# Later hi/lo splits of two operand blocks in the Strassen-style gate/up product, with an optional ordering argument on the split helper

A Trainium2 kernel in Tile, reviewed for correctness before it was run.

## The reference

~~~python
import jax, jax.numpy as jnp
from jax import lax
import numpy as np
D_MODEL = 1024
BATCH = 1
SEQ = 1024
DEPTH = 1
DEC_BATCH = 8
DEC_SEQ = 8
PAST_LEN = 8192
PAGE_SIZE = 128
N_META = 16
D_SCONV = D_MODEL // 2
SCONV_GROUPS = 8
SCONV_WIDTH = 3
SSM_HEAD_DIM = 64
SSM_HEADS = D_MODEL // SSM_HEAD_DIM
D_SSM = SSM_HEADS * SSM_HEAD_DIM
SSM_GROUPS = 2
HEADS_PER_GROUP = SSM_HEADS // SSM_GROUPS
SSM_STATE = 128
SSM_CONV_WIDTH = 4
SSD_CHUNK = 128
D_XBC = D_SSM + 2 * SSM_GROUPS * SSM_STATE
D_MIX = D_SCONV + D_SSM
D_IN = 3 * D_SCONV + D_SSM + D_XBC + SSM_HEADS
D_FF = -(-8 * D_MODEL // (3 * 256)) * 256
EPS = 1e-6
kernel_name = "hymba_sconv_ssd_decoder_step"
def rmsnorm(x, w):
    xf = x.astype(jnp.float32)
    y = xf * lax.rsqrt(jnp.mean(xf * xf, axis=-1, keepdims=True) + EPS) * w.astype(jnp.float32)
    return y.astype(x.dtype)
def group_rmsnorm(x, w, groups, out_dtype):
    shp = x.shape
    xf = x.astype(jnp.float32).reshape(shp[:-1] + (groups, shp[-1] // groups))
    xf = xf * lax.rsqrt(jnp.mean(xf * xf, axis=-1, keepdims=True) + EPS)
    return (xf.reshape(shp) * w.astype(jnp.float32)).astype(out_dtype)
def causal_dwconv(u, buf, w):
    full = jnp.concatenate([buf.astype(u.dtype), u], axis=1)
    L = u.shape[1]
    K = w.shape[0]
    out = full[:, 0:L] * w[0]
    for i in range(1, K):
        out = out + full[:, i:i + L] * w[i]
    return out, full[:, full.shape[1] - (K - 1):]
def ssd_chunked(x, dt, A, B, C, s0, chunk):
    b, L = x.shape[:2]
    nc = L // chunk
    x = x.reshape((b, nc, chunk) + x.shape[2:])
    dt = dt.reshape((b, nc, chunk) + dt.shape[2:])
    B = B.reshape((b, nc, chunk) + B.shape[2:])
    C = C.reshape((b, nc, chunk) + C.shape[2:])
    a_cum = jnp.cumsum(dt * A, axis=2)
    xdt = x * dt[..., None]
    seg = a_cum[:, :, :, None] - a_cum[:, :, None, :]
    causal = (jnp.arange(chunk)[:, None] >= jnp.arange(chunk)[None, :])[None, None, :, :, None, None]
    decay = jnp.exp(jnp.where(causal, seg, -jnp.inf))
    cb = jnp.einsum('bclgn,bcsgn->bclsg', C, B)
    y_diag = jnp.einsum('bclsg,bclsge,bcsgep->bclgep', cb, decay, xdt)
    decay_end = jnp.exp(a_cum[:, :, -1:] - a_cum)
    chunk_states = jnp.einsum('bclgn,bclge,bclgep->bcgepn', B, decay_end, xdt)
    chunk_decay = jnp.exp(a_cum[:, :, -1])
    def step(s, inp):
        dec, st = inp
        return dec[..., None, None] * s + st, s
    s_final, s_prev = lax.scan(step, s0, (jnp.moveaxis(chunk_decay, 1, 0),
                                          jnp.moveaxis(chunk_states.astype(jnp.float32), 1, 0)))
    s_prev = jnp.moveaxis(s_prev, 0, 1)
    y_off = jnp.einsum('bclgn,bcgepn,bclge->bclgep', C, s_prev, jnp.exp(a_cum))
    y = (y_diag + y_off).reshape((b, L) + x.shape[3:])
    return y, s_final
def hybrid_layer(h, buf_sc, buf_xbc, s0, segments,
                 norm_mix_pre, norm_mix_post, w_in, sconv_w, sconv_norm,
                 ssm_conv_w, ssm_conv_b, dt_bias, A_log, D_skip, ssm_norm, w_out,
                 norm_ffn_pre, norm_ffn_post, w_gate, w_up, w_down):
    b, L = h.shape[:2]
    hn = rmsnorm(h, norm_mix_pre)
    proj = hn @ w_in
    o1 = D_SCONV; o2 = 2 * D_SCONV; o3 = 3 * D_SCONV
    o4 = o3 + D_SSM; o5 = o4 + D_XBC
    gate_b = proj[..., :o1]
    gate_c = proj[..., o1:o2]
    hv = proj[..., o2:o3]
    z = proj[..., o3:o4]
    xbc = proj[..., o4:o5]
    dt_raw = proj[..., o5:]
    u = gate_c * hv
    conv_u, new_buf_sc = causal_dwconv(u, buf_sc, sconv_w)
    ya = group_rmsnorm(gate_b * conv_u, sconv_norm, SCONV_GROUPS, h.dtype)
    xbc_c, new_buf_xbc = causal_dwconv(xbc, buf_xbc, ssm_conv_w)
    xbc_c = jax.nn.silu(xbc_c + ssm_conv_b)
    xs = xbc_c[..., :D_SSM].reshape(b, L, SSM_GROUPS, HEADS_PER_GROUP, SSM_HEAD_DIM)
    Bm = xbc_c[..., D_SSM:D_SSM + SSM_GROUPS * SSM_STATE].reshape(b, L, SSM_GROUPS, SSM_STATE)
    Cm = xbc_c[..., D_SSM + SSM_GROUPS * SSM_STATE:].reshape(b, L, SSM_GROUPS, SSM_STATE)
    dt = jax.nn.softplus(dt_raw.astype(jnp.float32) + dt_bias.astype(jnp.float32))
    dt = dt.reshape(b, L, SSM_GROUPS, HEADS_PER_GROUP)
    A = -jnp.exp(A_log.astype(jnp.float32)).reshape(SSM_GROUPS, HEADS_PER_GROUP)
    s = s0.astype(jnp.float32)
    ys = []
    start = 0
    for length, chunk in segments:
        y_seg, s = ssd_chunked(xs[:, start:start + length], dt[:, start:start + length], A,
                               Bm[:, start:start + length], Cm[:, start:start + length], s, chunk)
        ys.append(y_seg)
        start += length
    y = jnp.concatenate(ys, axis=1) if len(ys) > 1 else ys[0]
    y = y + D_skip.astype(jnp.float32).reshape(SSM_GROUPS, HEADS_PER_GROUP)[:, :, None] * xs
    y = y.reshape(b, L, D_SSM) * jax.nn.silu(z.astype(jnp.float32))
    yb = group_rmsnorm(y, ssm_norm, SSM_GROUPS, h.dtype)
    mix = jnp.concatenate([ya, yb], axis=-1) @ w_out
    h = h + rmsnorm(mix, norm_mix_post)
    fn = rmsnorm(h, norm_ffn_pre)
    f = (jax.nn.silu(fn @ w_gate) * (fn @ w_up)) @ w_down
    h = h + rmsnorm(f, norm_ffn_post)
    return h, new_buf_sc, new_buf_xbc, s
def setup_inputs(seed: int = 0) -> dict:
    key = jax.random.key(seed)
    ks = jax.random.split(key, 24)
    f32 = jnp.float32
    n = lambda k, shp, s: jax.random.normal(k, shp, f32) * s
    gain = lambda k, shp: 1.0 + 0.05 * jax.random.normal(k, shp, f32)
    dt0 = jnp.exp(jax.random.uniform(ks[12], (DEPTH, SSM_HEADS), f32, np.log(1e-3), np.log(1e-1)))
    return {
        "x_prompt": n(ks[0], (BATCH, SEQ, D_MODEL), 1.0),
        "x_sample": n(ks[1], (DEC_BATCH, DEC_SEQ, D_MODEL), 1.0),
        "state_sconv": n(ks[2], (DEPTH, DEC_BATCH, SCONV_WIDTH - 1, D_SCONV), 1.0),
        "state_ssm_conv": n(ks[3], (DEPTH, DEC_BATCH, SSM_CONV_WIDTH - 1, D_XBC), 1.0),
        "state_ssm": n(ks[4], (DEPTH, DEC_BATCH, SSM_GROUPS, HEADS_PER_GROUP, SSM_HEAD_DIM, SSM_STATE), 0.5),
        "meta_tokens": n(ks[5], (N_META, D_MODEL), 1.0),
        "norm_mix_pre": gain(ks[6], (DEPTH, D_MODEL)),
        "norm_mix_post": gain(ks[7], (DEPTH, D_MODEL)),
        "w_in": n(ks[8], (DEPTH, D_MODEL, D_IN), D_MODEL ** -0.5),
        "sconv_w": n(ks[9], (DEPTH, SCONV_WIDTH, D_SCONV), SCONV_WIDTH ** -0.5),
        "sconv_norm": gain(ks[10], (DEPTH, D_SCONV)),
        "ssm_conv_w": n(ks[11], (DEPTH, SSM_CONV_WIDTH, D_XBC), SSM_CONV_WIDTH ** -0.5),
        "ssm_conv_b": n(ks[13], (DEPTH, D_XBC), 0.01),
        "dt_bias": dt0 + jnp.log(-jnp.expm1(-dt0)),
        "A_log": jnp.log(jax.random.uniform(ks[14], (DEPTH, SSM_HEADS), f32, 1.0, 16.0)),
        "D_skip": gain(ks[15], (DEPTH, SSM_HEADS)),
        "ssm_norm": gain(ks[16], (DEPTH, D_SSM)),
        "w_out": n(ks[17], (DEPTH, D_MIX, D_MODEL), D_MIX ** -0.5),
        "norm_ffn_pre": gain(ks[18], (DEPTH, D_MODEL)),
        "norm_ffn_post": gain(ks[19], (DEPTH, D_MODEL)),
        "w_gate": n(ks[20], (DEPTH, D_MODEL, D_FF), D_MODEL ** -0.5),
        "w_up": n(ks[21], (DEPTH, D_MODEL, D_FF), D_MODEL ** -0.5),
        "w_down": n(ks[22], (DEPTH, D_FF, D_MODEL), D_FF ** -0.5),
    }
def reference(x_prompt, x_sample, state_sconv, state_ssm_conv, state_ssm, meta_tokens,
              norm_mix_pre, norm_mix_post, w_in, sconv_w, sconv_norm, ssm_conv_w, ssm_conv_b,
              dt_bias, A_log, D_skip, ssm_norm, w_out, norm_ffn_pre, norm_ffn_post,
              w_gate, w_up, w_down):
    bp, seq = x_prompt.shape[:2]
    bs, dseq = x_sample.shape[:2]
    meta = jnp.broadcast_to(meta_tokens[None].astype(x_prompt.dtype), (bp, N_META, D_MODEL))
    hp = jnp.concatenate([meta, x_prompt], axis=1)
    hs = x_sample
    seg_p = ((N_META, N_META), (seq, SSD_CHUNK))
    seg_s = ((dseq, dseq),)
    p_sc, p_xbc, p_ssm, s_sc, s_xbc, s_ssm = [], [], [], [], [], []
    for l in range(DEPTH):
        lw = (norm_mix_pre[l], norm_mix_post[l], w_in[l], sconv_w[l], sconv_norm[l],
              ssm_conv_w[l], ssm_conv_b[l], dt_bias[l], A_log[l], D_skip[l], ssm_norm[l], w_out[l],
              norm_ffn_pre[l], norm_ffn_post[l], w_gate[l], w_up[l], w_down[l])
        hp, b1, b2, st = hybrid_layer(
            hp, jnp.zeros((bp, SCONV_WIDTH - 1, D_SCONV), hp.dtype),
            jnp.zeros((bp, SSM_CONV_WIDTH - 1, D_XBC), hp.dtype),
            jnp.zeros((bp, SSM_GROUPS, HEADS_PER_GROUP, SSM_HEAD_DIM, SSM_STATE), jnp.float32),
            seg_p, *lw)
        p_sc.append(b1); p_xbc.append(b2); p_ssm.append(st)
        hs, b1, b2, st = hybrid_layer(hs, state_sconv[l], state_ssm_conv[l], state_ssm[l], seg_s, *lw)
        s_sc.append(b1); s_xbc.append(b2); s_ssm.append(st)
    y_prompt = hp[:, N_META:]
    y_sample = hs
    return (y_prompt, y_sample, jnp.stack(p_sc), jnp.stack(p_xbc), jnp.stack(p_ssm),
            jnp.stack(s_sc), jnp.stack(s_xbc), jnp.stack(s_ssm))
_drawn_inputs = setup_inputs
def setup_inputs(seed=0):
    import zlib
    import numpy as np
    out = dict(_drawn_inputs(seed))
    spreads = {}
    factors = {'ssm_conv_b': 2.7, 'D_skip': 4.291}
    for name, (base, spread) in spreads.items():
        noise = np.random.default_rng([zlib.crc32(name.encode()), seed]).standard_normal(out[name].shape)
        drawn = base * np.exp(spread * noise) if base else spread * noise
        out[name] = __import__('jax').numpy.asarray(drawn.astype(out[name].dtype))
    for name, factor in factors.items():
        out[name] = (out[name] * factor).astype(out[name].dtype)
    return out
~~~

## The kernel before

This version passed the check below.

Parts that the change does not touch are left out, as marked.

~~~python
from contextlib import ExitStack
import concourse.bass as bass
import concourse.tile as tile
from concourse import mybir
from concourse.masks import make_identity
from concourse._compat import with_exitstack
F32 = mybir.dt.float32
F32R = mybir.dt.float32r
BF16 = mybir.dt.bfloat16
AF = mybir.ActivationFunctionType
ALU = mybir.AluOpType
PSUM = bass.MemoryType.PSUM
DRAM = bass.MemoryType.DRAM
P = 128
DM = 1024
KD = DM // P
NMETA = 16
SEQ = 1024
NCH = SEQ // P
NS = 8
LS = 8
TS0 = NMETA + SEQ
T = TS0 + NS * LS
H = 16
DFF = 2816
NF = DFF // P
EPS = 1e-6
CUTS = [(0, 272), (272, 384), (656, 448)]
NT = 448
TT = [(0, NMETA)] + [(NMETA + P * i, P) for i in range(NCH)] + [(TS0, NS * LS)]
O_GB, O_GC, O_HV, O_Z, O_X, O_DT = 0, 512, 1024, 1536, 2560, 4096
ROW = 1152
HPF = 500
NACC = 2
FM1 = range(8)
FM2 = range(10)
GM = range(4)
YB = 1
SAMP = {1: (0,), 2: (1,), 3: (2, 3), 4: (4, 5), 5: (6,), 6: (7,)}
LATE = (9,)
WIDE = True
SORD = "c0 c1 v0 v1 b0 c2 b1 v2 c3 b2 v3 b3"
RES = [1, 2, 3]
FNS = [5, 6, 7]
CONVS = 6
NSM = 2
HP1, HP2, HP3 = 2000, 200, 500
GROUPS = ((1, 2, 3), (4, 9, 5), (6, 7, 8))
ND = 3
HP4, HP5, HPW = 300, 1000, 300
FILL = [2, 2, 2, 3, 2, 2, 2, 2, 3]
FIN = {4: (1,), 5: (2, 3, 4), 6: (5,), 7: (6,), 8: (7,), 9: (8,)}
@with_exitstack
def hymba_kernel(ctx, tc, x_prompt, x_sample, state_sconv, state_ssm_conv, state_ssm, meta_tokens,
# ... lines 55 to 59 left out
    V, S, G, PE, SY = nc.vector, nc.scalar, nc.gpsimd, nc.tensor, nc.sync
# ... lines 61 to 71 left out
    cp = ctx.enter_context(tc.tile_pool(name="cp", bufs=1))
    tp = ctx.enter_context(tc.tile_pool(name="tp", bufs=2))
    wpx = tc.tile_pool(name="wp", bufs=1)
    wp = wpx.__enter__()
    dp = ctx.enter_context(tc.tile_pool(name="dp", bufs=1, space=DRAM))
    d_xbc = dp.tile([12, P, T], F32, name="d_xbc")
    d_z = dp.tile([8, P, T], F32, name="d_z")
    d_ya = dp.tile([4, P, T], F32, name="d_ya")
    d_yb = {i: dp.tile([8, P, w], F32, name=f"d_yb{i}") for i, (_, w) in enumerate(TT)}
    d_y = {i: dp.tile([8, P, w], F32, name=f"d_y{i}") for i, (_, w) in enumerate(TT)}
    d_h = {i: dp.tile([w, DM], F32, name=f"d_h{i}") for i, (_, w) in enumerate(TT)}
    d_a = dp.tile([H, NCH + 1, P], F32, name="d_a")
    d_a2 = {n: dp.tile([P, NF // 2, 512], F32, name=f"d_a{n}") for n in (1, 2, 6, 7, 5, 4, 3)}
    d_fs = dp.tile([NF, 2, P, 32], F32, name="d_fs")
    d_t = dp.tile([P, 4, NF // 2, 512], F32, name="d_t")
    lo_turn = [0]
    def minus(out, a, hi, eng=None):
        if eng is None:
            lo_turn[0] += 1
            eng = G if lo_turn[0] % 2 == 0 else V
        eng.tensor_tensor(out=out, in0=a, in1=hi.bitcast(F32), op=ALU.subtract)
    def split_w(src, kk, m, dst=None, eng=None):
        raw = wp.tile([P, kk * m], F32, tag="raw", name="raw", bufs=3)
        SY.dma_start(raw[:, :].rearrange("p (k m) -> p k m", m=m), src)
        if dst is None:
            dst = [wp.tile([P, kk * m], F32R, tag="w" + x, name="w" + x, bufs=2) for x in ("hi", "lo")]
        hi, lo = dst
        S.activation(hi[:, :], raw[:, :], AF.Copy)
        minus(lo[:, :], raw[:, :], hi[:, :], eng)
        return hi, lo
    ident = cp.tile([P, P], F32, name="ident")
    make_identity(nc, ident)
    ones = cp.tile([P, P], F32, name="ones")
    V.memset(ones, 1.0)
    U = cp.tile([P, P], F32, name="U")
    G.affine_select(out=U, in_=ones, compare_op=ALU.is_ge, fill=0.0, base=0,
                    pattern=[[1, P]], channel_multiplier=-1)
    bd8 = cp.tile([P, 64], F32, name="bd8")
# ... lines 110 to 115 left out
    Us = cp.tile([64, 64], F32, name="Us")
    V.tensor_tensor(out=Us, in0=bd8[0:64], in1=U[0:64, 0:64], op=ALU.mult)
    bd64 = cp.tile([P, P], F32, name="bd64")
# ... lines 119 to 121 left out
    I2 = cp.tile([32, H], F32, name="I2")
    V.tensor_tensor(out=I2, in0=ident[0:32, 0:16], in1=ident[0:32, 16:32], op=ALU.add)
    eps_c = cp.tile([P, 1], F32, name="eps_c")
    V.memset(eps_c, EPS)
    mhalf = cp.tile([P, 1], F32, name="mhalf")
    V.memset(mhalf, -0.5)
    def rstd_of(ss, w, d, name):
        v = tp.tile([P, 1], F32, tag="rv", name=name, bufs=4)
        V.tensor_scalar(out=v[:w], in0=ss[:w], scalar1=1.0 / d, scalar2=EPS, op0=ALU.mult, op1=ALU.add)
        r = tp.tile([P, 1], F32, tag="rr", name=name + "r", bufs=4)
        G.tensor_tensor(out=r[:w], in0=v[:w], in1=mhalf[:w], op=ALU.pow)
        return r
    def square_sum(pool, src, w, name):
        junk = pool.tile([P, DM], BF16, tag="junk", name=name + "j", bufs=1)
        ss = tp.tile([P, 1], F32, tag="ss", name=name, bufs=6)
        S.activation(junk[:w, :], src, AF.Square, accum_out=ss[:w])
        return ss
    prow = tc.tile_pool(name="prow", bufs=1, side="right")
    pr = prow.__enter__()
    pearly = tc.tile_pool(name="pearly", bufs=1, side="right")
    pe = pearly.__enter__()
    px = tc.tile_pool(name="px", bufs=1, side="right")
    pxo = px.__enter__()
    xprep = tc.tile_pool(name="xprep", bufs=1)
    xq = xprep.__enter__()
    psx = tc.tile_pool(name="psA", bufs=2, space=PSUM, reuse_waits="tile")
    ps = psx.__enter__()
    xts = {}
    MS = NMETA + NS * LS
    def load_x(i):
        xts[i] = xq.tile([P, DM], F32, tag="tok", name=f"xt{i}", bufs=8)
# ... lines 153 to 158 left out
    pre_bc = xq.tile([P, DM], F32, name="pre_bc")
# ... lines 160 to 162 left out
    xh = [pxo.tile([P, KD, n], F32R, name=f"xh{t}") for t, (_, n) in enumerate(CUTS)]
    xl = [pxo.tile([P, KD, n], F32R, name=f"xl{t}") for t, (_, n) in enumerate(CUTS)]
    def row_tile(name):
        return pr.tile([P, ROW], F32, tag="row", name=name, bufs=5)
    def weights(c0, eng=None):
        return split_w(w_in[:, c0:c0 + P].rearrange("(k p) m -> p k m", p=P), KD, P, eng=eng)
    def big(name):
        return ps.tile([P, DM], F32, tag="big", name=name)
    turn = [0, None]
    def bank(name):
        q = turn[0] % 6
        turn[0] += 1
        if q < 2:
            return ps.tile([P, 512], F32, tag="acc", name=name, bufs=NACC)
# ... lines 177 to 179 left out
    def project_tile(w_, t, name, wide=False, skip=0):
# ... lines 181 to 184 left out
        acc = bank(f"{name}_{t}") if wide else ps.tile([P, 512], F32, tag="acc", name=f"{name}_{t}", bufs=NACC)
# ... lines 186 to 208 left out
    def conv(acc, row, pad, wcol, bcol, wv):
        smp = sample_rows(row, pad)
        for dst, src in ((acc[:, 0:TS0], lambda i: row[:, i:i + TS0]),
                         (b_i(acc[:, TS0:T]), lambda i: smp[:, :, i:i + LS])):
            S.activation(dst, src(pad), AF.Identity, scale=wv[:, wcol(pad):wcol(pad) + 1],
                         bias=0.0 if bcol is None else wv[:, bcol:bcol + 1])
            for i in range(pad):
                V.scalar_tensor_tensor(out=dst, in0=src(i), scalar=wv[:, wcol(i):wcol(i) + 1], in1=dst,
                                       op0=ALU.mult, op1=ALU.add)
    def dt_tile(t):
        c0, n = CUTS[t]
        acc = ps.tile([P, 512], F32, tag="acc", name=f"dt_{t}", bufs=NACC)[:2 * H, :n]
# ... lines 221 to 231 left out
    def xbc_tile(st, t, wide=False):
# ... lines 233 to 235 left out
        for pc, rc in parts(t, 3):
            if rc is not None:
                S.activation(row[:, rc], pt[:, pc], AF.Copy)
            else:
                S.activation(smp[:, :, 3:3 + LS], b_i(pt[:, pc]), AF.Copy)
    def xbc_end(st):
        j, row, _ = st
# ... lines 243 to 254 left out
    def split_x(i):
        xt, w = xts[i], P if i else MS
        pt = ps.tile([P, KD, P], F32, tag="big", name=f"xT{i}")
        for k in range(KD):
            PE.transpose(pt[:, k, :w], xt[:w, k * P:(k + 1) * P], ident[:w, :w])
        for t0, c0, n in ((TT[i][0], 0, P),) if i else ((0, 0, NMETA), (TS0, NMETA, NS * LS)):
            t = max(q for q in range(3) if CUTS[q][0] <= t0)
            sl = slice(t0 - CUTS[t][0], t0 - CUTS[t][0] + n)
            dh, dl = xh[t][:, :, sl], xl[t][:, :, sl]
            S.activation(dh, pt[:, :, c0:c0 + n], AF.Copy)
            V.tensor_tensor(out=dl, in0=pt[:, :, c0:c0 + n], in1=dh.bitcast(F32), op=ALU.subtract)
    xlast = pe.tile([P, 12, 27], F32, tag="xlast", name="xlast")
    slast = pe.tile([P, 4, 18], F32, tag="slast", name="slast")
    xhist = pe.tile([P, 12, 24], F32, tag="xhist", name="xhist")
    shist = pe.tile([P, 4, 16], F32, tag="shist", name="shist")
# ... lines 270 to 276 left out
    wdr = xq.tile([P, KD, H], F32, tag="wdr", name="wdr")
    SY.dma_start(wdr, w_in[:, O_DT:O_DT + H].rearrange("(k p) m -> p k m", p=P))
    wd = xq.tile([P, KD, 2 * H], F32R, tag="wd", name="wd")
    S.activation(wd[:, :, 0:H], wdr, AF.Copy)
    V.tensor_tensor(out=wd[:, :, H:2 * H], in0=wdr, in1=wd[:, :, 0:H].bitcast(F32), op=ALU.subtract)
    split_x(0)
# ... lines 283 to 296 left out
    for hist, flat, r, j0, n in ((xhist, xflat, 24, 0, 6), (xhist, xflat, 24, 6, 6), (shist, sflat, 16, 0, 4)):
        st = row_tile(f"hist{r}{j0}")
        SY.dma_start(st[:r, :n * P], flat[:, j0 * P:(j0 + n) * P])
        pth = ps.tile([P, n, r], F32, tag="small", name=f"pth{r}{j0}", bufs=NSM)
# ... lines 301 to 303 left out
    NV = 84
    vr = xq.tile([NV, P], F32, name="vr")
# ... lines 306 to 310 left out
    hb = cp.tile([P, 3 * H], F32, name="hb")
    for i, v in enumerate((dt_bias, A_log, D_skip)):
        SY.dma_start(hb[:, i * H:(i + 1) * H], v[0].partition_broadcast(P))
    Dp = cp.tile([P, 8], F32, name="Dp")
# ... lines 315 to 317 left out
    Aneg = cp.tile([P, H], F32, name="Aneg")
    S.activation(Aneg, hb[:, H:2 * H], AF.Exp)
    V.tensor_scalar(out=Aneg, in0=Aneg, scalar1=-1.0, scalar2=None, op0=ALU.mult)
    vec = cp.tile([P, NV], F32, name="vec")
    ptv = ps.tile([P, NV], F32, tag="small", name="ptv", bufs=NSM)
# ... lines 323 to 336 left out
    pfx = tc.tile_pool(name="pf", bufs=1, reuse_waits="tile")
    pf = pfx.__enter__()
    p1 = tc.tile_pool(name="p1", bufs=1, reuse_waits="tile")
# ... lines 340 to 342 left out
    def m_tile(name):
        return po.tile([P, 8, P], F32, tag="M", name=name, bufs=3)
    NC2 = NCH + 2
    pd = ps.tile([P, NC2, H], F32, tag="small", name="pd", bufs=NSM)
    for i, (t0, w) in enumerate(TT):
        PE.matmul(pd[:w, i, :], dtT[:2 * H, t0:t0 + w], I2, start=True, stop=True)
    def sc(name):
        return po.tile([P, NC2, H], F32, tag="sc_" + name, name=name)
# ... lines 351 to 353 left out
    wdt = po.tile([NMETA, 1, H], F32, tag="wdt", name="wdt")
# ... lines 355 to 372 left out
    for dst, lhs in ((a_tok, (U, U[0:NMETA, 0:NMETA], Us)), (a_end, (ones, ones[0:NMETA, 0:NMETA], bd8[0:64]))):
        pc = ps.tile([P, NC2, H], F32, tag="small", name="pc", bufs=NSM)
        for o, l, r_, d in zip(valid(pc), lhs, valid(da), valid(dst)):
            PE.matmul(o.rearrange("p c h -> p (c h)"), l, r_.rearrange("p c h -> p (c h)"), start=True, stop=True)
            V.tensor_copy(d, o)
    cdec = po.tile([P, NCH, H], F32, tag="cdec", name="cdec")
# ... lines 379 to 385 left out
    aTs = po.tile([H, NS * LS], F32, tag="soe", name="aTs")
    for c0, n in ((0, 4), (4, 4), (8, 1)):
        pa = ps.tile([P, 4, P], F32, tag="small", name=f"pa{c0}", bufs=NSM)
# ... lines 389 to 403 left out
    def load_xb(i):
        t0, w = TT[i]
        xb = po.tile([P, 12, P], F32, tag="xb", name=f"xb{i}", bufs=2)
        SY.dma_start(xb[:, :, :w], d_xbc[:, :, t0:t0 + w].rearrange("j p t -> p j t"))
        return xb
    def tokens(xb, i, want_dt):
# ... lines 410 to 413 left out
        pb = ps.tile([P, 2 * P], F32, tag="small", name=f"pb{i}", bufs=NSM)
        for g in range(2):
            PE.transpose(pb[:w, g * P:(g + 1) * P], xb[:, 8 + g, :w], ident)
        bt = po.tile([P, 2 * P], F32, tag="btS" if i > NCH else "bt", name=f"bt{i}")
        S.activation(bt[:w], pb[:w], AF.Copy)
        out = [bt]
        for wgt, nm in ((dt, "xd"), (wdt, "xw")):
            o = po.tile([P, DM], F32, tag=nm, name=f"{nm}{i}")
            src, eng = (px_, V) if nm == "xd" or not want_dt else (out[1], G)
            if nm == "xd" and not want_dt:
                continue
            m = wgt if src is px_ else dend
            eng.tensor_tensor(out=o[:w].rearrange("p (h e) -> p h e", h=H),
                              in0=src[:w].rearrange("p (h e) -> p h e", h=H),
                              in1=m[:w, i, :].unsqueeze(2).to_broadcast([w, H, 64]), op=ALU.mult)
            out.append(o)
        return out
    def y_of(i, xb, bt, xd, off):
# ... lines 432 to 434 left out
        if smp:
            E = po.tile([P, 8, NS * LS], F32, tag="ES", name="ES")
            y = po.tile([P, 8, NS * LS], F32, tag="yS", name="yS")
        else:
            E = po.tile([P, 8, P], F32, tag="E", name=f"E{i}")
            y = po.tile([P, 8, P], F32, tag="y", name=f"y{i}", bufs=YB)
# ... lines 441 to 444 left out
        pcb = ps.tile([P, 2, P], F32, tag="small", name=f"pcb{i}", bufs=NSM)
        cb = po.tile([P, 2, P], F32, tag="cb", name=f"cb{i}")
# ... lines 447 to 452 left out
        for g in range(2):
            M = m_tile(f"M{i}{g}")
# ... lines 455 to 465 left out
            Ms.append(M)
        if not smp:
            po_ = big(f"po{i}")
            pov = po_.rearrange("p (j t) -> p j t", j=8)
            off(pov)
        for j in range(8):
            S.activation(y[:, j, :w], xb[:, j, :w], AF.Copy, scale=Dp[:, j:j + 1])
        if not smp:
            V.tensor_tensor(out=E, in0=pov, in1=E, op=ALU.mult)
        pd_ = big(f"pd{i}")
        pdv = pd_.rearrange("p (j t) -> p j t", j=8)
        for h in range(H):
            e = h % 2
            PE.matmul(pdv[64 * e:64 * e + 64, h // 2, :w], xd[:w, h * 64:(h + 1) * 64], Ms[h // 8][:w, h % 8, :w],
                      start=True, stop=True)
        if not smp:
            G.tensor_tensor(out=y, in0=y, in1=E, op=ALU.add)
        V.tensor_tensor(out=y[:, :, :w], in0=pdv[:, :, :w], in1=y[:, :, :w], op=ALU.add)
# ... lines 484 to 486 left out
    def finish(i):
        t0, w = TT[i]
        y = pf.tile([P, 8, P], F32, tag="yf", name=f"yf{i}")
        SY.dma_start(y[:, :, :w], d_y[i][:, :, :].rearrange("j p t -> p j t"))
        zt = pf.tile([P, 8, P], F32, tag="zt", name=f"zt{i}")
# ... lines 492 to 496 left out
        sg = pf.tile([P, 2, P], F32, tag="sg", name=f"sg{i}")
        V.tensor_reduce(out=sg[:, :, :w], in_=sq[:, :, :w].rearrange("p (g j) t -> p g t j", g=2),
                        axis=mybir.AxisListType.X, op=ALU.add)
        pn = ps.tile([P, 2, P], F32, tag="small", name=f"pn{i}", bufs=NSM)
# ... lines 501 to 519 left out
    Sp = po.tile([P, DM], F32, tag="S", name="S0", bufs=2)
# ... lines 521 to 532 left out
    def sconv_gate(j):
        gc = srow["gc", j] = row_tile(f"gc{j}")
        for t, sl, pt in project(O_GC + j * P, f"pc{j}"):
            with tc.high_priority(offset=HPF):
                S.activation(gc[:, sl], pt, AF.Copy)
    def sconv_conv(j):
        gc, u = srow["gc", j], row_tile(f"u{j}")
# ... lines 540 to 542 left out
        for t, sl, pt in project(O_HV + j * P, f"ph{j}"):
            for pc, rc in parts(t, 2):
                g_ = gc[:, sl.start + pc.start:sl.start + pc.stop]
                with tc.high_priority(offset=HPF):
                    if rc is not None:
                        V.tensor_tensor(out=u[:, rc], in0=pt[:, pc], in1=g_, op=ALU.mult)
                    else:
# ... lines 550 to 553 left out
    def sconv_out(j):
        gc = srow["gc", j]
        for t, sl, pt in project(O_GB + j * P, f"pb{j}", NMETA):
# ... lines 557 to 562 left out
            pn = ps.tile([P, NT], F32, tag="small", name=f"sn{j}{t}", bufs=NSM)[:, :sl.stop - sl.start]
# ... lines 564 to 572 left out
    def ssd_chunk(i):
# ... lines 574 to 583 left out
        Sn = po.tile([P, DM], F32, tag="S", name=f"S{i}", bufs=2)
# ... lines 585 to 590 left out
    def samples_begin():
# ... lines 592 to 595 left out
        xs2 = po.tile([P, DM], F32R, tag="xs2", name="xs2")
        S.activation(xs2[0:w], xw[:w], AF.Copy)
        G.tensor_tensor(out=xs2[w:2 * w], in0=xw[:w], in1=xs2[0:w].bitcast(F32), op=ALU.subtract)
        bh = po.tile([P, 2 * P], F32R, tag="cb", name="bh")
        S.activation(bh[:w], bt[:w], AF.Copy)
        V.tensor_tensor(out=bt[w:2 * w], in0=bt[:w], in1=bh[:w].bitcast(F32), op=ALU.subtract)
        cs = po.tile([P, 2, NS, 3, LS], BF16, tag="cS", name="cS")
        rest = po.tile([P, 2, P], F32, tag="cb", name="cR")[:, :, :w]
# ... lines 604 to 612 left out
    def sample_state(u, st):
# ... lines 614 to 619 left out
        if u % 2 == 0:
            b1 = po.tile([P, 4, P], F32R, tag="bm1", name=f"bm1{u}")
            b2 = po.tile([w, 4, P], F32R, tag="bm2", name=f"bm2{u}")
            mk = [bd8[h:h + w, tl].rearrange("p (b i) -> p b i", i=LS)[:, :, 0:1].to_broadcast([w, 4, P]) for h in (0, w)]
            for dst, h in ((b1[0:w], 0), (b1[w:2 * w], 0), (b2, w)):
                G.tensor_tensor(out=dst, in0=bt[h:h + w, g * P:(g + 1) * P].unsqueeze(1).to_broadcast([w, 4, P]),
                                in1=mk[h // w], op=ALU.mult)
            bms[0] = b1, b2
# ... lines 628 to 635 left out
        s0t = po.tile([P, 3, DM], BF16, tag="s0t", name=f"s0t{u}")
        S.activation(s0t[:, 0, :], pt, AF.Copy)
        V.tensor_tensor(out=pt, in0=pt, in1=s0t[:, 0, :], op=ALU.subtract)
        S.activation(s0t[:, 1, :], pt, AF.Copy)
        V.tensor_tensor(out=s0t[:, 2, :], in0=pt, in1=s0t[:, 1, :], op=ALU.subtract)
        pt = big(f"s1p{u}")
# ... lines 642 to 654 left out
        pv = ps.tile([P, 8, 3, LS], F32, tag="small", name=f"so{u}", bufs=NSM)
# ... lines 656 to 659 left out
        t = po.tile([P, 2, 4 * LS], F32, tag="soe", name=f"soe{u}")
# ... lines 661 to 676 left out
    def final_state():
# ... lines 678 to 680 left out
        o = po.tile([P, DM], F32, tag="xw", name="fso")
        S.activation(o, pt, AF.Copy)
        SY.dma_start(o_s_p[0, 0].rearrange("g e p n -> (g e p) n").rearrange("(j q) n -> q j n", q=P),
                     o[:, :].rearrange("p (j n) -> p j n", j=8))
# ... lines 685 to 708 left out
    pmx = tc.tile_pool(name="pm", bufs=1, reuse_waits="tile")
# ... lines 710 to 714 left out
    pt = ps.tile([P, 4, P], F32, tag="small", name="slp", bufs=NSM)
# ... lines 716 to 725 left out
    NH = 4 * P
    pb = ctx.enter_context(tc.tile_pool(name="pb", bufs=1, side="right", reuse_waits="tile"))
    pxrx = [tc.tile_pool(name=f"pxr{n}", bufs=1, side="right", reuse_waits="tile") for n in range(2)]
    pxr = [x.__enter__() for x in pxrx]
    phx = tc.tile_pool(name="ph", bufs=1, side="right", reuse_waits="tile")
    ph = phx.__enter__()
    W2 = 2 * NS * LS
    def merge(dst, src, w, name, pool):
        tmp = pool.tile([NS * LS, 512], F32, tag="mtmp", name=name, bufs=1)
        S.activation(tmp, src[w:2 * w], AF.Copy)
        V.tensor_tensor(out=dst, in0=src[:w], in1=tmp, op=ALU.add)
    post_bc = ph.tile([P, DM], F32, name="post_bc")
    SY.dma_start(post_bc, norm_mix_post[0].partition_broadcast(P))
    ffn_bc = ph.tile([P, DM], F32, name="ffn_bc")
    SY.dma_start(ffn_bc, norm_ffn_pre[0].partition_broadcast(P))
    xr = [[pxr[n].tile([P, 4, HT], F32, name=f"xr{q}{n}") for n in range(2)] for q in range(2)]
    B1 = [[pb.tile([P, 4, HT], F32R, name=f"B{q}1{x}") for x in "hl"] for q in range(2)]
    shift = pb.tile([P, 24], F32, name="shift")
# ... lines 744 to 748 left out
    def etile(tag, name, bufs, pool):
        return two(pool.tile([P, HT], F32, tag=tag, name=name, bufs=bufs)[:, :])
    def ptile(tag, name):
        return etile(tag, name, {"p1": 2 * ND, "f11": 1}[tag], pb)
    def h_tile(i, pts):
        t0, w = TT[i]
        h = ph.tile([P, DM], F32, tag="h", name=f"h{i}", bufs=3)
        if w == P:
            S.activation(h[:, 0:512], pts[0], AF.Copy)
            V.tensor_copy(h[:, 512:], pts[1])
        else:
# ... lines 760 to 762 left out
    def residual(i, h):
        t0, w = TT[i]
        r = rstd_of(square_sum(ph, h[:w, :], w, f"ms{i}"), w, DM, f"mr{i}")
        xt = ph.tile([P, DM], F32, tag="tok", name=f"xt2{i}", bufs=3)
# ... lines 767 to 776 left out
    def fn_tile(i, h):
        t0, w = TT[i]
        xt = ph.tile([P, DM], F32, tag="tok", name=f"hn{i}", bufs=3)
# ... lines 780 to 782 left out
        if late:
            both = psf[0].tile([P, 2, 512], F32, tag="pr", name=f"fT{i}", bufs=4)
        for q in range(2):
            if late:
                pt = both[:, q, :]
            else:
                pt = ps.tile([P, 512], F32, tag="small", name=f"fT{i}{q}", bufs=NSM)[:, :]
# ... lines 790 to 793 left out
            for n, cs, ts in pieces(i):
                S.activation(xr[q][n][:, :, cs], pt[:, :, ts], AF.Copy)
                if n == 0:
                    bh, bl = (b[:, :, cs] for b in B1[q])
                    S.activation(bh, pt[:, :, ts], AF.Copy)
                    V.tensor_tensor(out=bl, in0=pt[:, :, ts], in1=bh.bitcast(F32), op=ALU.subtract)
    mix = {}
    def load_mix(part, tiles):
        nb = 8 if part == "b" else 4
        for i in sorted(tiles):
            t0, w = TT[i]
            raw = pm.tile([P, nb, P], F32, tag="mr" + part, name=f"mr{part}{i}", bufs=2)
            src = d_yb[i][:, :, :] if part == "b" else d_ya[:, :, t0:t0 + w]
            SY.dma_start(raw[:, :, :w], src.rearrange("j p t -> p j t"))
            mh = pm.tile([P, nb, P], F32R, tag="mh" + part, name=f"mh{part}{i}", bufs=4)
            if w == P:
                ml = pm.tile([P, nb, P], F32R, tag="ml" + part, name=f"ml{part}{i}", bufs=4)
                lo = ml
            else:
                ml, lo = None, mh[:, :, w:2 * w]
            S.activation(mh[:, :, :w], raw[:, :, :w], AF.Copy)
            minus(lo, raw[:, :, :w], mh[:, :, :w], V)
            mix[part, i] = mh, ml
    WG = {"g": w_gate, "u": w_up}
    early = {}
    def early_weights(x, q):
        src = WG[x][:, 2 * q * P:(2 * q + 1) * P].rearrange("(k p) m -> p k m", p=P)
        if q < 2:
            raw = wp.tile([P, KD * P], F32, tag="raw", name=f"we{x}{q}", bufs=3)[:, :].rearrange("p (k m) -> p k m", m=P)
        if q == 0:
            hi, lo = (pm.tile([P, KD, P], F32R, tag=f"m{y}b", name=f"we{x}{y}", bufs=4)[:, :, :] for y in "hl")
        elif q == 1:
            hi, lo = (wp.tile([P, DM], F32R, tag=f"w{y}", name=f"we{x}1{y}", bufs=2)[:, :]
                      .rearrange("p (k m) -> p k m", m=P) for y in ("hi", "lo"))
        else:
            if x == "g":
                early["raw"] = pw_[0].tile([P, KD, 2 * P], F32, tag="raw", name=f"we{q}", bufs=2)
            h = 4 * (x == "u")
            raw = early["raw"][:, h:h + 4, :].rearrange("p k (a m) -> p (k a) m", m=P)
            hi, lo = (pw_[0].tile([P, 2, 4, P], F32R, tag="w", name=f"we{x}{q}{y}", bufs=8)[:, :, :, :]
                      .rearrange("p a k m -> p (a k) m") for y in "hl")
        SY.dma_start(raw, src)
        S.activation(hi, raw, AF.Copy)
        V.tensor_tensor(out=lo, in0=raw, in1=hi.bitcast(F32), op=ALU.subtract)
        early[x, q] = [[[t[:, k, :] for k in range(4 * h, 4 * h + 4)] for t in (hi, lo)] for h in range(2)]
# ... lines 839 to 842 left out
    for gi, tiles in enumerate(GROUPS):
        turn[0] = 2
        accs = {i: [bank(f"o{i}{c}") for c in range(2)] for i in tiles}
        for n, k in enumerate([4, 5, 6, 7, 8, 9, 10, 11, 0, 1, 2, 3]):
            nv = vec[:, 72 + k:73 + k]
            with tc.high_priority(offset=HPW):
                raw = wp.tile([P, DM], F32, tag="raw", name=f"wo{k}", bufs=3)
                SY.dma_start(raw, w_out[k * P:(k + 1) * P, :])
                hi = wp.tile([P, DM], F32R, tag="whi", name=f"woh{k}", bufs=2)
                lo = wp.tile([P, DM], F32R, tag="wlo", name=f"wol{k}", bufs=2)
                S.activation(hi, raw, AF.Copy, scale=nv)
                V.scalar_tensor_tensor(out=lo, in0=raw, scalar=nv, in1=hi[:, :].bitcast(F32), op0=ALU.mult,
                                       op1=ALU.subtract)
            for i in tiles:
                mh, ml = mix["b" if k >= 4 else "a", i]
                kb = k - 4 if k >= 4 else k
                steps = [(mh, hi), (mh, lo)] + ([(ml, hi)] if ml is not None else [])
                for q, (l, r_) in enumerate(steps):
                    for c in range(2):
# ... lines 862 to 879 left out
    NQ = NF // 2
    def wraw(x, q):
        raw = pw.tile([P, KD, 2 * P], F32, tag="raw", name=f"w{x}{q}", bufs=2)
        SY.dma_start(raw, WG[x][:, 2 * q * P:(2 * q + 2) * P].rearrange("(k p) m -> p k m", p=P))
        return [[raw[:, 4 * k:4 * k + 4, m * P:(m + 1) * P] for k in range(2)] for m in range(2)]
    def wsplit(src, name):
        w_ = pw.tile([P, 2, 4, P], F32R, tag="w", name=name, bufs=8)
        S.activation(w_[:, 0], src, AF.Copy)
        V.tensor_tensor(out=w_[:, 1], in0=src, in1=w_[:, 0].bitcast(F32), op=ALU.subtract)
        return [[w_[:, x, k, :] for k in range(4)] for x in range(2)]
    def product(acc, w_, b, start):
        for k in range(4):
            for x, (l, r_) in enumerate(((0, 0), (0, 1), (1, 0))):
                for c in range(2):
                    PE.matmul(acc[:, c, 0:W1], w_[l][k], b[r_][:, k, c * W1:(c + 1) * W1],
                              start=start and k == 0 and x == 0, stop=k == 3 and x == 2,
                              skip_group_check=not start)
    def pacc(name):
        return psf[0].tile([P, 2, 512], F32, tag="pr", name=name, bufs=4)
    p1s = {}
    def store_f(n, q, m, h, f):
        f = flat(f)
# ... lines 902 to 904 left out
    def first(q, As=None):
        acc, ws = {}, {}
        for x in "gu":
            if As is None:
                ws[x] = early[x, q]
            else:
                A = As[x]
                ws[x] = [wsplit(A[0][0], f"a11{x}{q}"), wsplit(A[0][1], f"a12{x}{q}")]
        for x in "gu":
            acc[x] = pacc(f"x{x}{q}")
            product(acc[x], ws[x][0], B1[0], True)
            p1s[x, q] = ptile("p1", f"p1{x}{q}")
            S.activation(p1s[x, q], acc[x][:, :, 0:W1], AF.Copy)
        for x in "gu":
            product(acc[x], ws[x][1], B1[1], False)
# ... lines 920 to 924 left out
    def sums(x, q, A):
        (a11, a12), (a21, a22) = A
        s2 = pb.tile([P, 4, P], F32, tag="s", name=f"s{x}{q}", bufs=1)
# ... lines 928 to 937 left out
    def rest(q, ws, a11):
        Y = {x: pacc(f"y{x}{q}") for x in "gu"}
        u2, u3, Z = {}, {}, {}
        v = lambda a: a[:, :, 0:W1]
        for x in "gu":
            product(Y[x], ws[x][0], T2, True)
            u2[x] = etile("u2", f"u2{x}{q}", 3, pev)
            V.tensor_tensor(out=u2[x], in0=v(Y[x]), in1=p1s[x, q], op=ALU.add)
        for x in "gu":
            product(Y[x], ws[x][1], T3, False)
            u3[x] = etile("u3", f"u3{x}{q}", 3, pev)
            V.tensor_tensor(out=u3[x], in0=v(Y[x]), in1=p1s[x, q], op=ALU.add)
        for x in "gu":
            Z[x] = pacc(f"z{x}{q}")
            product(Z[x], ws[x][2], T1, True)
            V.tensor_tensor(out=u3[x], in0=v(Z[x]), in1=u3[x], op=ALU.add)
        S.activation(u3["g"], u3["g"], AF.Silu)
        V.tensor_tensor(out=u3["u"], in0=u3["u"], in1=u3["g"], op=ALU.mult)
        store_f(4, q, 1, 1, u3["u"])
        for x in "gu":
            product(Y[x], ws[x][3], T4, False)
        for x in "gu":
            V.tensor_tensor(out=p1s[x, q], in0=v(Y[x]), in1=p1s[x, q], op=ALU.add)
        S.activation(p1s["g", q], p1s["g", q], AF.Silu)
        V.tensor_tensor(out=p1s["u", q], in0=p1s["u", q], in1=p1s["g", q], op=ALU.mult)
        store_f(2, q, 1, 0, p1s["u", q])
        for x in "gu":
            product(Z[x], ws[x][4], B22, False)
        for x in "gu":
            V.tensor_tensor(out=u2[x], in0=v(Z[x]), in1=u2[x], op=ALU.add)
        S.activation(u2["g"], u2["g"], AF.Silu)
        V.tensor_tensor(out=u2["u"], in0=u2["u"], in1=u2["g"], op=ALU.mult)
        store_f(0, q, 0, 1, u2["u"])
        a12, a21, a22, s2 = (flat(t)[:, 0:NH] for t in (p1s["u", q], u2["u"], u3["u"], xr[(q + 1) % 2][0][:, :, :]))
        a11 = a11[:, 0:NH]
        V.tensor_tensor(out=a21, in0=a11, in1=a21, op=ALU.subtract)
# ... lines 974 to 980 left out
    def down_sums(q):
        t = flat(xr[q % 2][0][:, :, :])[:, 0:2048]
        SY.dma_start(t.rearrange("p (k m) -> p k m", k=2), w_down[2 * q * P:(2 * q + 2) * P, :].rearrange("(k p) m -> p k m", p=P))
        b11, b12, b21, b22 = (t[:, n * 512:(n + 1) * 512] for n in range(4))
        V.tensor_tensor(out=b11, in0=b12, in1=b11, op=ALU.subtract)
        V.tensor_tensor(out=b12, in0=b22, in1=b12, op=ALU.subtract)
        V.tensor_tensor(out=b22, in0=b22, in1=b11, op=ALU.subtract)
        V.tensor_tensor(out=b21, in0=b21, in1=b22, op=ALU.subtract)
        SY.dma_start(d_t[:, :, q], t.rearrange("p (n m) -> p n m", n=4))
    psx.__exit__(None, None, None)
    psf.append(ctx.enter_context(tc.tile_pool(name="psF", bufs=1, space=PSUM, reuse_waits="tile")))
# ... lines 992 to 1004 left out
    for names in (("T4", "T1"), ("B22", "T3", "T2")):
        pt_ = ctx.enter_context(tc.tile_pool(name="pt" + names[0], bufs=1, reuse_waits="tile"))
        tts += [[pt_.tile([P, 4, HT], F32R, tag=n + x, name=n + x, bufs=1) for x in "hl" if n + x != "T3l"]
                for n in names]
    T4, T1, B22, T3, T2 = tts
    t2 = pt_.tile([P, 4, HT], F32, tag="T3l", name="t2", bufs=1)
    pw = ctx.enter_context(tc.tile_pool(name="pw", bufs=1, reuse_waits="tile"))
    pw_.append(pw)
    def bsplit(dst, src):
        S.activation(dst[0], src, AF.Copy)
        V.tensor_tensor(out=dst[1], in0=src, in1=dst[0][:, :, :].bitcast(F32), op=ALU.subtract)
    (b11, b12), (b21, b22) = xr
    V.tensor_tensor(out=b11, in0=b12, in1=b11, op=ALU.subtract)
    V.tensor_tensor(out=t2, in0=b22, in1=b11, op=ALU.subtract)
    for x in "gu":
        early_weights(x, 2)
    bsplit(T2, t2)
    A0 = {x: wraw(x, 0) for x in "gu"}
    ws0 = {x: sums(x, 0, A0[x]) for x in "gu"}
    first(2)
    V.tensor_tensor(out=b21, in0=b21, in1=t2, op=ALU.subtract)
    T3.append(pt_.tile([P, 4, HT], F32R, tag="T3l", name="T3l", bufs=1))
    V.tensor_tensor(out=b12, in0=b22, in1=b12, op=ALU.subtract)
    bsplit(T3, b12)
    for t in (T1, T4, B22):
        S.activation(t[0][:, 0, 0:1], p1s["u", 2][:, 0, 0:1], AF.Copy)
    bsplit(T1, b11)
    bsplit(T4, b21)
    bsplit(B22, b22)
    pxrx[1].__exit__(None, None, None)
    pevx = tc.tile_pool(name="pev", bufs=1, side="right", reuse_waits="tile")
    pev = pevx.__enter__()
    down_sums(0)
    for q in range(NQ):
        if q:
# ... lines 1040 to 1049 left out
    ORDER = (1, 2, 6, 7, 4, 5, 3)
    TIDX = {5: 0, 7: 1, 4: 2, 6: 3}
    BATCH = ((0, 2), (2, 2), (4, 2), (6, 2), (8, 2), (10, 1))
    whole = lambda t: t[:, :, :].rearrange("p k n -> p (k n)")[:, 0:2048]
    sring = [tuple(whole(t)[:, h * 1024:h * 1024 + 1024] for t in a) for a in (B1[0], B1[1], T2, T3) for h in range(2)]
    junk = whole(T1[0])[:, 0:512]
    raws = [pw.tile([P, KD, 2 * P], F32, tag="raw", name=f"draw{n}", bufs=2)[:, :, :].rearrange("p k m -> p (k m)")
            for n in range(2)]
    raws += [pt_.tile([P, 4 * HT], F32, tag="B22" + x, name="drawb" + x, bufs=1) for x in "hl"]
# ... lines 1059 to 1062 left out
    def load(i):
# ... lines 1064 to 1066 left out
        if n in TIDX:
            src = d_t[:, TIDX[n], q0:q0 + k]
        else:
            r, c = {1: (0, 0), 2: (1, 0), 3: (1, 1)}[n]
            src = w_down.rearrange("(k r p) m -> p k r m", r=2, p=P)[:, q0:q0 + k, r, c * 512:(c + 1) * 512]
        SY.dma_start(b.rearrange("p (k m) -> p k m", m=512), src)
        wt = [pw.tile([P, 2, 4, P], F32R, tag="w", name="wd", bufs=8)[:, :, :, :].rearrange("p x k m -> p (x k m)")
              for _ in range(2)]
        out = []
        for x, (hi, lo) in ((a, sring[i % 8]), (b, wt)):
            hi, lo = hi[:, 0:k * 512], lo[:, 0:k * 512]
            S.activation(hi, x, AF.Copy)
            minus(lo, x, hi, V)
            out.append([(hi[:, j * 512:(j + 1) * 512], lo[:, j * 512:(j + 1) * 512]) for j in range(k)])
        loaded[i] = out
    W = NS * LS
    NSR = 4 * HT // P
    fsm = [t[:, :, :].rearrange("p k n -> p (k n)").rearrange("p (j t) -> p j t", t=P) for t in T4]
    def load_fs(q0, k):
        raw = draw()[:, 0:2 * k * W].rearrange("p (j t) -> p j t", t=W)
        for h in range(2):
            SY.dma_start(raw[:, :, h * 32:(h + 1) * 32], d_fs[2 * q0:2 * (q0 + k), h].rearrange("j p t -> p j t"))
        for t, a, b in ((fsm[0], 0, NSR), (fsm[1], NSR, NF)):
            lo, hi = max(a, 2 * q0), min(b, 2 * (q0 + k))
            if lo < hi:
                o, r = t[:, lo - a:hi - a, :], raw[:, lo - 2 * q0:hi - 2 * q0, :]
                S.activation(o[:, :, 0:W], r, AF.Copy)
                minus(o[:, :, W:2 * W], r, o[:, :, 0:W], V)
    steps = [(n, q0, k) for n in ORDER for q0, k in BATCH]
# ... lines 1096 to 1103 left out
    pd = ctx.enter_context(tc.tile_pool(name="pd", bufs=1, side="right", reuse_waits="tile"))
    c_u2, c_u3, c_11 = (pd.tile([P, 4, 512], F32, name=f"c_{n}") for n in ("u2", "u3", "11"))
    fpost = pd.tile([P, DM], F32, name="fpost")
    SY.dma_start(fpost, norm_ffn_post[0].partition_broadcast(P))
    c_s = pd.tile([NS * LS, DM], F32, name="c_s")
    s_tmp = pd.tile([NS * LS, 512], F32, name="s_tmp")
    rows_ = [flat(ptile("p1", f"c_p1{n}"))[:, 0:512] for n in range(6)]
    c_p1, s_p1 = rows_[0:4], rows_[4]
    hts = [rows_[5], flat(ptile("f11", "c_h1"))[:, 0:512],
           pb.tile([P, 4, P], F32, tag="s", name="c_h2", bufs=1)[:, :, :].rearrange("p k m -> p (k m)")]
    hturn = [0]
    part, v0 = {}, {}
    def finish_half(c, i, dst):
        t0, w = TT[i]
        cs = slice(c * 512, (c + 1) * 512)
        part[i, c] = dst
        ss = tp.tile([P, 1], F32, tag="ss", name=f"fs{i}{c}", bufs=6)
        S.activation(junk[:w], dst, AF.Square, accum_out=ss[:w])
        if c == 1 and 1 <= i <= 4:
            part[i, c] = c_u3[:, i - 1, :]
        V.tensor_tensor(out=part[i, c], in0=dst, in1=fpost[:w, cs], op=ALU.mult)
        if c == 0:
            v0[i] = tp.tile([P, 1], F32, tag="v0", name=f"v0{i}", bufs=22)
# ... lines 1127 to 1131 left out
        r = tp.tile([P, 1], F32, tag="rr", name=f"fr{i}", bufs=4)
# ... lines 1133 to 1144 left out
    def merge_s(c, acc, add=None):
        dst = c_s[:, c * 512:(c + 1) * 512]
        if add is not None:
            V.tensor_tensor(out=add, in0=acc, in1=add, op=ALU.add)
            acc = add
        S.activation(s_tmp, acc[W:2 * W], AF.Copy)
        V.tensor_tensor(out=dst, in0=acc[0:W], in1=s_tmp, op=ALU.add)
        finish_half(c, 9, dst)
    def evict(n, t, acc):
        p1, u2, u3, c11 = c_p1[t], c_u2[:, t, :], c_u3[:, t, :], c_11[:, t, :]
        if n < 3:
            if t % 2 == 0:
                S.activation(p1 if n == 1 else c11, acc, AF.Copy)
            else:
                V.tensor_copy(p1 if n == 1 else c11, acc)
# ... lines 1160 to 1163 left out
        elif n == 6:
            V.tensor_tensor(out=u2, in0=acc, in1=p1, op=ALU.add)
        elif n == 7:
            V.tensor_tensor(out=u3, in0=acc, in1=p1, op=ALU.add)
# ... lines 1168 to 1173 left out
        else:
            V.tensor_tensor(out=u2, in0=acc, in1=u2, op=ALU.add)
            finish_half(1, t + 1, u2)
    OPENS = (1, 6, 5)
    for i, (n, q0, k) in enumerate(steps):
# ... lines 1179 to 1192 left out
        def mm(t, q, sx, wx):
            st, en = n in OPENS and q == 0, q == NQ - 1
            tl = slice(t * P, (t + 1) * P)
            for x, y in ((0, 0), (0, 1), (1, 0)):
                PE.matmul(accs[t], sx[x][:, tl], wx[y], start=st and x + y == 0, stop=en and x == 1,
                          skip_group_check=n not in OPENS)
        def sblock(j):
            return fsm[j // NSR][:, j % NSR, :]
        def mm_s(q, wx):
            if n not in (1, 2, 5, 3):
                return
            st, en = n in OPENS and q == 0, q == NQ - 1
            for y in range(2):
                PE.matmul(sacc, sblock(2 * q + (n in (2, 3))), wx[y], start=st and y == 0, stop=en and y == 1,
                          skip_group_check=n not in OPENS)
        if i + 1 == len(steps):
            for t in range(4):
# ... lines 1210 to 1218 left out
        if q0 + k == NQ:
            for q, sx, wx in late:
                mm_s(q, wx)
            if n == 1:
                S.activation(s_p1, sacc, AF.Copy)
            elif n == 2:
                merge_s(0, sacc)
# ... lines 1226 to 1231 left out
_INS = ['x_prompt', 'x_sample', 'state_sconv', 'state_ssm_conv', 'state_ssm', 'meta_tokens',
# ... lines 1233 to 1235 left out
_OUTS = [(1, 1024, 1024), (8, 8, 1024), (1, 1, 2, 512), (1, 1, 3, 1536), (1, 1, 2, 8, 64, 128),
         (1, 8, 2, 512), (1, 8, 3, 1536), (1, 8, 2, 8, 64, 128)]
def kernel(**inputs):
# ... lines 1239 to 1245 left out
    for name in _INS:
        a = _np.ascontiguousarray(inputs[name])
        arrays[f"in_{name}_dram"] = a
        args.append(nc.dram_tensor(f"in_{name}_dram", a.shape, _mybir.dt.from_np(a.dtype), kind="ExternalInput").ap())
    for i, shape in enumerate(_OUTS):
        args.append(nc.dram_tensor(f"out_{i}_dram", shape, _mybir.dt.float32, kind="ExternalOutput").ap())
# ... lines 1252 to 1256 left out
~~~

## The change

The change takes the float32r hi/lo splits of `T4` and `B22` off the critical stretch before the first `rest` pass. Of `T1`, `T4` and `B22`, only `T1` is still split up front. The other two are split inside `rest(0)`, right after the first product has been added into `u2["g"]`. `bsplit` gains a `behind` argument that writes one element of the destination from a given tile, so that ScalarE and VectorE finish the urgent eviction before they start the two large splits.

~~~diff
--- before.py
+++ after.py
@@ -942,8 +942,11 @@
         for x in "gu":
             product(Y[x], ws[x][0], T2, True)
             u2[x] = etile("u2", f"u2{x}{q}", 3, pev)
             V.tensor_tensor(out=u2[x], in0=v(Y[x]), in1=p1s[x, q], op=ALU.add)
+            if (x, q) == ("g", 0):
+                bsplit(T4, b21, u2[x])
+                bsplit(B22, b22, u2[x])
         for x in "gu":
             product(Y[x], ws[x][1], T3, False)
             u3[x] = etile("u3", f"u3{x}{q}", 3, pev)
             V.tensor_tensor(out=u3[x], in0=v(Y[x]), in1=p1s[x, q], op=ALU.add)
@@ -1009,9 +1012,11 @@
     T4, T1, B22, T3, T2 = tts
     t2 = pt_.tile([P, 4, HT], F32, tag="T3l", name="t2", bufs=1)
     pw = ctx.enter_context(tc.tile_pool(name="pw", bufs=1, reuse_waits="tile"))
     pw_.append(pw)
-    def bsplit(dst, src):
+    def bsplit(dst, src, behind=None):
+        if behind is not None:
+            S.activation(dst[0][:, 0, 0:1], behind[:, 0, 0:1], AF.Copy)
         S.activation(dst[0], src, AF.Copy)
         V.tensor_tensor(out=dst[1], in0=src, in1=dst[0][:, :, :].bitcast(F32), op=ALU.subtract)
     (b11, b12), (b21, b22) = xr
     V.tensor_tensor(out=b11, in0=b12, in1=b11, op=ALU.subtract)
@@ -1025,13 +1030,9 @@
     V.tensor_tensor(out=b21, in0=b21, in1=t2, op=ALU.subtract)
     T3.append(pt_.tile([P, 4, HT], F32R, tag="T3l", name="T3l", bufs=1))
     V.tensor_tensor(out=b12, in0=b22, in1=b12, op=ALU.subtract)
     bsplit(T3, b12)
-    for t in (T1, T4, B22):
-        S.activation(t[0][:, 0, 0:1], p1s["u", 2][:, 0, 0:1], AF.Copy)
-    bsplit(T1, b11)
-    bsplit(T4, b21)
-    bsplit(B22, b22)
+    bsplit(T1, b11, p1s["u", 2])
     pxrx[1].__exit__(None, None, None)
     pevx = tc.tile_pool(name="pev", bufs=1, side="right", reuse_waits="tile")
     pev = pevx.__enter__()
     down_sums(0)
~~~

## The check

The check is the build for the chip, then a run in the instruction-level simulator with its race detector on. The run must end, and the outputs must be finite and agree with the reference within bounds. The ways it can end:

A. it passes
B. a data race: two accesses to the same memory (SBUF, PSUM or DRAM) that nothing orders, a PSUM bank conflict among them
C. a semaphore race: a wait that different increments can meet, or an increment or clear that is not ordered with a wait and can change what the wait sees
D. deadlock or hang: instructions wait on each other for ever, whether the build finds the cycle, the simulator stops, or the run times out
E. NaN or inf turns up in an output or on the way
F. wrong values: finite, but they differ from the reference by more than the check allows
G. a read of memory that was never written or still holds another tile's data, or an access out of bounds
H. the build refuses the kernel: no space, an operand or instruction that the hardware rules do not allow, or a check of the builder such as low-precision accumulation
I. the chip stops the program with an error

## The review, before the run

**Lifetime of the sources (least trust).** `(b11, b12), (b21, b22) = xr`, and `xr[q][n]` comes from `pxr[n]`. So `b11` and `b21` live in pool `pxr0`, and `b12` and `b22` in `pxr1`.

The old code read `b22` for the last time in `bsplit(B22, b22)`, just before `pxrx[1].__exit__(None, None, None)`. The new code still closes `pxr1` there and opens `pev` on the same right side. It then reads `b22` in `bsplit(B22, b22, u2[x])` inside `rest(0)`, so a tile is read after its pool was closed and its bytes were handed on.

**What orders the two.** A tile's release depends on all of its accessors, and two of `b22`'s accessors are now the late ScalarE copy and the VectorE subtract. The first instruction of that split is `S.activation(dst[0][:, 0, 0:1], behind[:, 0, 0:1], AF.Copy)` with `behind = u2["g"]`. The full copy follows it as a write after a write on the same bytes, so the read of `b22` waits for `u2["g"]`.

`u2["g"]` is `etile("u2", ..., 3, pev)`, in the pool that reuses `pxr1`'s space. If its slot waits for `b22`, the cycle is: `u2["g"]` waits for the release of `b22`, the release waits for the `B22` split, and the split waits for `u2["g"]`. No reordering breaks that.

**Do they overlap?** `HT` is not shown; 544 fits `d_fs` (32 sample columns per half) and `NH = 512`. Then each `xr` tile is 4·544·4 = 8704 bytes per partition and `pxr1` is 17408. The visible `pev` tags are 2·3·2176 = 13056 bytes, more than one `xr` tile, so `pev` must reach into `b22`.

With both pools flush to the same edge, the `u2` slots may fall mostly on `b12` and the `u3` slots on `b22`. If reuse is judged per tile (`reuse_waits="tile"`) and the first slot lies on `b12`, the cycle opens: `u3` merely waits for the split. If the pool counts as a whole, or the slot touches `b22`, it closes. The builder may also reject use of a tile from a closed pool outright. No visible line closes this suspicion.

**`b21`.** Its pool stays open. `down_sums(0)` writes `xr[0][0]`, which is `b11`, after the `T1` split in code order. `rest(0)` reuses `xr[1][0]` as `s2` only at its end, after the `T4` split. `down_sums(1)` would write `b21`, and its call is hidden; the alternation suggests it follows `rest(0)`. A small wrong-value risk remains.

**Consumers.** `product(Y[x], ws[x][3], T4, False)` and `product(Z[x], ws[x][4], B22, False)` come after the splits in code order and only read the tiles. `T1` is split before the loop. All are safe. The splits run once, guarded by `(x, q) == ("g", 0)`, and the operands stay resident for later `q`.

**Scope of names.** `bsplit`, `b21` and `b22` are bound in the enclosing function before `rest(0)` runs. The same names in `down_sums` are local. Safe unless the hidden lines of `rest` rebind them.

**Marker write.** `u2[x]` has the `[P, 2, W1]` shape, so `behind[:, 0, 0:1]` is valid. It is written before it is read, and the destination element is overwritten by the full copy. `u2["g"]` is later updated in place, an ordinary write after a read.

**PSUM.** No accumulator, start flag or bank changes. `Y`, `Z` and `p1s` keep their order, so there is no new bank conflict.

**Operand rules and numerics.** The same ScalarE copy and VectorE subtract run on the same shapes and dtypes; only their time changes. No NaN source is added if the bytes of `b22` survive.

**Semaphores.** All are generated by the scheduler; none is hand-written here.

The weakest place is `bsplit(B22, b22, u2[x])`: it reads from a closed pool and is held behind a tile of the pool that replaced it.

Chances: A 0.29, B 0.05, C 0.01, D 0.33, E 0.01, F 0.04, G 0.09, H 0.17, I 0.01.

Forecast: D

## The result

The version deadlocked.

~~~text
DeadlockException: Deadlock detected!
Tile f11r1_7236 (needed by I-7237, InstDMACopy from kernel.py::1047) is waiting for a slot of tag 'f11' of pool 'pb' (bufs=1); all of that tag's slots are held by f11r0_6941.
Tile wg2_7561 (needed by I-7562, InstDMACopy from kernel.py::883) is waiting for a slot of tag 'raw' of pool 'pw' (bufs=2); all of that tag's slots are held by wg1_7232, wu1_7234.
Tile yg1_7278 (needed by I-7280, InstMatmult from kernel.py::894) is waiting for a slot of tag 'pr' of pool 'psF' (bufs=4); all of that tag's slots are held by yg0_6943, yu0_6944, zg0_7055, zu0_7081.
Tile s1g1_7248 (needed by I-7249, InstActivation from kernel.py::887) is waiting for a slot of tag 'w' of pool 'pw' (bufs=8); all of that tag's slots are held by a22g0_6790, a22u0_6810, s2g1_7241, s3g0_6782, s3g1_7244, s3u0_6802, s4g0_6793, s4u0_6813.
If the tiles on a line above must be live at the same time, raise bufs= for their tag or give some of them another tag.
  line 1253, in kernel: with _tile.TileContext(nc, schedule_with_timeline_sim=True) as tc:
~~~

## The repair

A later version passed the same check. Against the failing version:

~~~diff
--- before.py
+++ after.py
@@ -939,19 +939,18 @@
         Y = {x: pacc(f"y{x}{q}") for x in "gu"}
         u2, u3, Z = {}, {}, {}
         v = lambda a: a[:, :, 0:W1]
         for x in "gu":
             product(Y[x], ws[x][0], T2, True)
             u2[x] = etile("u2", f"u2{x}{q}", 3, pev)
             V.tensor_tensor(out=u2[x], in0=v(Y[x]), in1=p1s[x, q], op=ALU.add)
             if (x, q) == ("g", 0):
                 bsplit(T4, b21, u2[x])
-                bsplit(B22, b22, u2[x])
         for x in "gu":
             product(Y[x], ws[x][1], T3, False)
             u3[x] = etile("u3", f"u3{x}{q}", 3, pev)
             V.tensor_tensor(out=u3[x], in0=v(Y[x]), in1=p1s[x, q], op=ALU.add)
         for x in "gu":
             Z[x] = pacc(f"z{x}{q}")
             product(Z[x], ws[x][2], T1, True)
             V.tensor_tensor(out=u3[x], in0=v(Z[x]), in1=u3[x], op=ALU.add)
         S.activation(u3["g"], u3["g"], AF.Silu)
@@ -1025,18 +1024,19 @@
         early_weights(x, 2)
     bsplit(T2, t2)
     A0 = {x: wraw(x, 0) for x in "gu"}
     ws0 = {x: sums(x, 0, A0[x]) for x in "gu"}
     first(2)
     V.tensor_tensor(out=b21, in0=b21, in1=t2, op=ALU.subtract)
     T3.append(pt_.tile([P, 4, HT], F32R, tag="T3l", name="T3l", bufs=1))
     V.tensor_tensor(out=b12, in0=b22, in1=b12, op=ALU.subtract)
     bsplit(T3, b12)
+    bsplit(B22, b22, p1s["u", 2])
     bsplit(T1, b11, p1s["u", 2])
     pxrx[1].__exit__(None, None, None)
     pevx = tc.tile_pool(name="pev", bufs=1, side="right", reuse_waits="tile")
     pev = pevx.__enter__()
     down_sums(0)
     for q in range(NQ):
         if q:
             As = {x: wraw(x, q) for x in "gu"}
         if q >= ND:
~~~

## Which parts matter

Each of these was run through the same check:

- only the part of the repair at lines 948 to 948 (from `bsplit(B22, b22, u2[x])`) of the failing version: was refused by the build ("  line 1252, in kernel: with _tile.TileContext(nc, schedule_with_timeline_sim=True) as tc:")
- only the part of the repair at lines 1034 to 1034 (from `bsplit(T1, b11, p1s["u", 2])`) of the failing version: deadlocked ("DeadlockException: Deadlock detected! / Tile drawbh_11457 (needed by I-11468, InstDMACopy from kernel.py::1074) is waiting for a slot of tag 'B22h' of pool 'ptB22' (bufs=1); all of that tag's slots are held by B22h_6748. / Tile drawbl_11458 (needed by I-11476, InstDMACopy from kernel.py::1074) is waiting for a slot of tag 'B22l' of pool 'ptB22' (bufs=1); all of that tag's slots are held by B22l_6749.")

## Why

**The fault.** The cause is `bsplit(B22, b22, u2[x])` inside `rest(0)`. It reads `b22` after `pxrx[1].__exit__(None, None, None)` closed that tile's pool. It also ties that read to a tile of `pev`, the pool opened next on the same side.

**Code order.**
1. The pool of `b22` closes and `pev` opens.
2. In `rest(0)`, `u2["g"]` gets its first write from `V.tensor_tensor(out=u2[x], in0=v(Y[x]), in1=p1s[x, q], op=ALU.add)`.
3. The marker copy reads `u2["g"]` and writes one element per partition of `B22[0]`.
4. The full copy writes the same tile and reads `b22`; the subtract reads `b22` again.

The waiter, `u2["g"]`, stands before the last readers of the holder, `b22`. If the waiter's bytes overlap the holder's, step 2 needs the release of `b22`. That release needs step 4, step 4 follows step 3, and step 3 needs step 2.

**How the message fits.** No line names `u2`, whose tag has three slots. Its wait would be for space of a closed pool, while the message lists only waits for slots of a tag. The four lines look like work queued behind an unfinished `rest(0)`.

`yg1` (q = 1) needs one of four `pr` slots. All are held by `yg0`, `yu0`, `zg0` and `zu0` (q = 0), which stand earlier in code.

The `w` holders include `s3`, `s4` and `a22` of both `g0` and `u0`, but no `s1` or `s2` of those. If the names follow the usual Winograd sums, the products with `T2` and `T1` were placed and those with `T3` were not. A `T3` product writes `Y[x]` again after the `u2` addition has read it. The `T1` products use a fresh `Z[x]` and can go ahead. That puts the stop at the `u2` addition. The mapping is inferred, because most of `sums` is left out.

**The repair.** It deletes the late split and puts `bsplit(B22, b22, p1s["u", 2])` before the pool closes. The last reads of `b22` then precede the close and depend on `p1s`, not on a tile of `pev`. This cures the cycle.

The runs of parts show that both lines are needed:
- With the early split added but the late one kept, the kernel still deadlocked. The early copy does not help while the late read remains.
- With the late split only deleted, the build refused the kernel. The visible code then never fills `B22`, though `product(Z[x], ws[x][4], B22, False)` reads it. The quoted text gives no reason, so that link is an inference.

The late `bsplit(T4, b21, u2[x])` is not at fault: the passing repair keeps it, and `b21` lives in the pool that stays open. The passing repair also keeps the `T1` split as the change left it.

**Not settled.** `HT` and the pool addresses are not shown, so the overlap of `u2["g"]` with `b22` is inferred. The deadlock with both splits names other slots (`B22h`, `B22l`, waited for by `drawbh` and `drawbl`), and the evidence does not explain the difference. Whether a late split of `B22` without the marker would build is not run.

## On a chip

The build stops, so no program reaches a chip. If the tiles overlap as inferred, the fault is more than an objection of the checker: obeying the waits would hang, as the Trainium skill's "Debugging Trainium Hangs" says of unsatisfiable dependencies, and dropping the wait would let `u2["g"]` overwrite `b22` before it is read. This rests on the code and the inferred overlap; nothing on hardware is shown.

## The review in hindsight

The forecast was right, and the mechanism it named is the one the repair removes. The deciding step was to follow `b22` past `pxrx[1].__exit__(None, None, None)` and then add the marker's dependency: "`u2["g"]` waits for the release of `b22`, the release waits for the `B22` split, and the split waits for `u2["g"]`."

It rightly kept `b21` apart because "Its pool stays open". The small wrong-value risk it left there is answered by the repair, which keeps the late `T4` split and passes.

It left open whether the first `u2` slot lies on `b12` or on `b22`. The lines that fix those addresses are left out, so the narrow margin between D and A was fair. It also allowed that the builder might reject a tile used after its pool closes; the failing build shows no such refusal, only the deadlock.

## What to carry to other kernels

When a change moves a read later, find the pool of every source tile and check that the read still stands before that pool's close. If it does not, look at which pool takes the space next. A read held behind a tile of that pool can form a cycle, and the deadlock message may list only later work stuck on slots. In the run here, adding an earlier copy of the work did not help while the late read remained.
